# A change to a kernel

A Trainium2 kernel in raw Bass. Each change is traced through the code before it is run; then its result is given, and at the end why.

## The inputs

From the reference program:

~~~python
D_MODEL = 2048
BATCH = 1
SEQ = 512
DEPTH = 1
SB_HEADS = 16
SB_HEAD_DIM = 64
SB_WIDTH = SB_HEADS * SB_HEAD_DIM
SB_BLOCK = 128
RWKV_HEADS = 16
RWKV_HEAD_DIM = 64
RWKV_WIDTH = RWKV_HEADS * RWKV_HEAD_DIM
DECAY_LORA = 64
ICLR_LORA = 64
GATE_LORA = 160
N_SHIFT_MIX = 6
GN_EPS = 64e-5
IN_COLS = 3 * SB_WIDTH + 4 * RWKV_WIDTH + 2 * D_MODEL
IN_SPLITS = (SB_WIDTH, 2 * SB_WIDTH, 3 * SB_WIDTH,
             3 * SB_WIDTH + RWKV_WIDTH, 3 * SB_WIDTH + 2 * RWKV_WIDTH,
             3 * SB_WIDTH + 3 * RWKV_WIDTH, 3 * SB_WIDTH + 4 * RWKV_WIDTH,
             3 * SB_WIDTH + 4 * RWKV_WIDTH + D_MODEL)
PEER_HEADS = 8
PEER_TOPK = 16
N_KEYS = 128
N_EXPERTS = N_KEYS * N_KEYS
PEER_KEY_DIM = 256
PEER_CHUNK = 128
PLE_DIM = 256
LN_EPS = 1e-5
DEEPNORM_ALPHA = (2 * DEPTH) ** 0.25
DEEPNORM_BETA = (8 * DEPTH) ** -0.25
kernel_name = 'hybrid_stickbreak_rwkv7_peer_block'
~~~

The reference program's inputs, by name, type and shape:

~~~text
x: float32 [1, 512, 2048]
p: float32 [1, 1, 512, 256]
w_in: float32 [1, 2048, 11264]
rwkv_mu: float32 [1, 6, 1024]
rwkv_w0: float32 [1, 1024]
rwkv_w_lora1: float32 [1, 1024, 64]
rwkv_w_lora2: float32 [1, 64, 1024]
rwkv_a0: float32 [1, 1024]
rwkv_a_lora1: float32 [1, 1024, 64]
rwkv_a_lora2: float32 [1, 64, 1024]
rwkv_g_lora1: float32 [1, 1024, 160]
rwkv_g_lora2: float32 [1, 160, 1024]
rwkv_k_k: float32 [1, 1024]
rwkv_k_a: float32 [1, 1024]
rwkv_r_k: float32 [1, 16, 64]
rwkv_lnx_w: float32 [1, 1024]
rwkv_lnx_b: float32 [1, 1024]
w_up_a: float32 [1, 1024, 2048]
w_up_b: float32 [1, 1024, 2048]
w_o: float32 [1, 2048, 2048]
ln1_w: float32 [1, 2048]
ln1_b: float32 [1, 2048]
peer_w_q: float32 [1, 2048, 2048]
peer_sub_keys: float32 [1, 2, 128, 128]
peer_u: float32 [1, 16384, 2048]
peer_v: float32 [1, 16384, 2048]
ple_w_gate: float32 [1, 2048, 2048]
ple_w_proj: float32 [1, 256, 2048]
ln2_w: float32 [1, 2048]
ln2_b: float32 [1, 2048]
~~~

## The kernel

This version passes the check below. Parts that the changes do not touch are left out, as marked.

~~~python
import itertools
import math
from contextlib import ExitStack
import concourse.bass as bass
from concourse import mybir
P = 128
T = 512
D = 2048
KT = D // P
NB = T // P
IN_COLS = 11264
F32 = mybir.dt.float32
# ... lines 13 to 19 left out
    def sem(name):
        made.append(nc.alloc_semaphore(prefix + name))
        return made[-1]
# ... lines 23 to 27 left out
class Steps:
    def __init__(self, eng_sem, first, names):
        self.sem, self.first, self.names = eng_sem, first, names.split()
    def at(self, turn, name):
        return turn * len(self.names) + (self.first + self.names.index(name) + 1)
    def end(self, turns):
        return self.first + turns * len(self.names)
class Turn:
    def __init__(self, eng, steps, turn):
        self.eng, self.steps, self.turn, self.n = eng, steps, turn, 0
# ... lines 38 to 41 left out
    def then(self, name, ins):
        self.mark(name, ins)
        self.eng.wait_ge(self.steps.sem, self.steps.at(self.turn, name))
class Setup:
    def __init__(self, pool, sem):
        self.pool, self.sem, self.n = pool, sem, 0
# ... lines 48 to 59 left out
def split(act, dve, part, whole, hi, lo, done):
    if part == "hi":
        return act.activation(hi, whole, ACT.Copy).then_inc(done, 1)
    return dve.tensor_tensor(lo, whole, hi.bitcast(F32), ALU.subtract).then_inc(done, 1)
def product(pe, out, lhs, rhs, first, last):
# ... lines 65 to 72 stand in the diff
    return dve.transpose(out.rearrange("p c (g i) -> p g c i", i=32),
# ... lines 74 to 80 stand in the diff
    ov = proj_t.rearrange("(g b p) t -> g p b t", b=2, p=P)
    with ExitStack() as ctx:
        sem = semaphores(nc, ctx, "a_")
        def sb(name, shape, dt=F32):
            return ctx.enter_context(nc.sbuf_tensor("a_" + name, shape, dt))
        ident = sb("ident", [P, P])
        xin = sb("xin", [P, NB, D])
        u_raw = [xin[:, r, :].rearrange("p (g f) -> p g f", g=4) for r in range(2)]
        u_turn = [xin[:, 2 + r, :].rearrange("p (c e) -> p c e", e=P) for r in range(2)]
        raw = [sb(f"raw{u}", [P, KT, GW]) for u in range(2)]
# ... lines 91 to 96 left out
        raw_in = [sem(f"raw_in{u}") for u in range(2)]
# ... lines 98 to 100 left out
        u_in, u_stored = [sem(f"u_in{r}") for r in range(2)], [sem(f"u_stored{r}") for r in range(2)]
        u_turned = sem("u_turned")
        block = ctx.enter_context(nc.Block())
        uv = turn_view(expert_u)
        def looped(eng, before, step):
            before()
            with eng.Fori(0, NQ // 4 - 1) as i:
                for s in range(4):
                    step(i * 4 + s, i, s, True)
            for s in range(4):
                step(NQ - 4 + s, NQ // 4 - 1, s, s < 2)
# ... lines 112 to 115 left out
        def _(sp):
            for n in range(NB):
                sp.dma_start(xin[:, n, :], xv[:, n, :]).then_inc(x_in[n], 16)
            for u in range(2):
                sp.sem_inc(stored[u], 16)
                sp.dma_start(raw[u][:, :, :], wv[u]).then_inc(raw_in[u], 16)
# ... lines 122 to 125 left out
            def load_u(q, r):
                for z in range(4):
                    src = uv[q, z] if isinstance(q, int) else uv[bass.ds(q, 1), z].rearrange("b i g j -> (b i) g j")
                    sp.dma_start(u_raw[r][32 * z:32 * z + 32, :, :], src).then_inc(u_in[r], 16)
            def store_u(q, r):
                sp.wait_ge(u_turned, q * Q + Q)
                dst = turned_d[q] if isinstance(q, int) else \
                    turned_d[bass.ds(q, 1)].rearrange("q p c e -> (q p) c e")
                sp.dma_start(dst, u_turn[r]).then_inc(u_stored[r], 16)
            sp.wait_ge(x_turned, KT)
            for r in range(2):
                sp.sem_inc(u_stored[r], 16)
                load_u(r, r)
            with sp.Fori(0, NQ // 4 - 1) as i:
                for s in range(4):
                    if s % 2 == 0:
                        sp.wait_ge(lo_done, i * 4 + (s + 2))
                        sp.dma_start(raw[s // 2][:, :, :],
                                     wv[bass.ds(i * 2 + (2 + s // 2), 1)].rearrange("g p k c -> (g p) k c"))\
                          .then_inc(raw_in[s // 2], 16)
                    store_u(i * 4 + s, s % 2)
                    load_u(i * 4 + (s + 2), s % 2)
                    if s >= 2:
                        store(i * 2 + (s - 2), s - 2, ov[bass.ds(i * 2 + (s - 2), 1)].rearrange("g p b t -> (g p) b t"))
            for s in range(4):
                store_u(NQ - 4 + s, s % 2)
                if s < 2:
                    load_u(NQ - 2 + s, s % 2)
                else:
                    store(NQ // 2 - 4 + s, s - 2, ov[NQ // 2 - 4 + s])
            for u in range(2):
                sp.wait_ge(stored[u], 16 * (NQ // 4) + 16)
                sp.wait_ge(u_stored[u], 16 * (NQ // 2) + 16)
# ... lines 159 to 178 left out
        def halves(eng, part, copy, done):
            odd = part == "lo"
            def part_of(q, i, s):
                u, b = s // 2, s % 2
                eng.wait_ge(raw_in[u], i * 16 + 16)
# ... lines 184 to 186 left out
                split(nc.scalar, nc.vector, part, raw[u][:, :, b * P:(b + 1) * P], w[0][s][:, :, :], w[1][s][:, :, :],
                      done)
            def before():
                eng.sem_inc(out_done[odd], 2)
                for k in range(KT):
# ... lines 192 to 194 left out
                    split(nc.scalar, nc.vector, part, ps[:, k % 8, :], xt[0][:, k, :], xt[1][:, k, :],
# ... lines 196 to 198 left out
            def step(q, i, s, more):
# ... lines 200 to 205 left out
                if odd:
                    eng.wait_ge(u_in[s % 2], i * 128 + 64 * (s // 2 + 1))
                    eng.wait_ge(u_stored[s % 2], i * 32 + 16 * (s // 2 + 1))
                    for c in range(Q):
                        turn(eng, u_turn[s % 2][:, Q * c:Q * c + Q, :], u_raw[s % 2], c).then_inc(u_turned, 1)
            looped(eng, before, step)
        @block.scalar
        def _(act):
            halves(act, "hi", nc.scalar.copy, hi_done)
# ... lines 215 to 219 left out
HD = 64
W = 1024
MB = W // P
H = W // HD
# ... lines 224 to 231 left out
        def sb(name, shape, dt=F32):
            return ctx.enter_context(nc.sbuf_tensor("b_" + name, shape, dt))
        sem = semaphores(nc, ctx, "b_")
# ... lines 235 to 532 left out
def rwkv_scan(nc, ar_d, bk_t_d, g_d, v_d, decay_d, wt_d, y_d):
    with ExitStack() as ctx:
        def sb(name, shape, dt=F32):
            return ctx.enter_context(nc.sbuf_tensor("s_" + name, shape, dt))
        sem = semaphores(nc, ctx, "s_")
# ... lines 538 to 541 left out
        uv = [sb(f"uv{u}", [P, H, HD]) for u in range(2)]
# ... lines 543 to 558 left out
        X, U, Y, S = (bank_pair(n) for n in range(4))
        @block.sync
        def _(sp):
            sp.dma_start(dec[:, :, :], decay_d).then_inc(dec_in, 16)
            def load(turn, u):
                def at(d):
                    return d[turn] if isinstance(turn, int) else \
                        d[bass.ds(turn, 1)].rearrange("o p a b -> (o p) a b")
                sp.dma_start(ar[u][:, :, :], at(ar_d)).then_inc(loaded[u], 16)
                sp.dma_start(g[u][:, :, :], at(g_d)).then_inc(loaded[u], 16)
                sp.dma_start(uv[u][L:P, :, :].rearrange("s (m e) j -> s m (e j)", e=2), at(v_d)).then_inc(loaded[u], 16)
# ... lines 570 to 578 left out
        def _(pool):
            for u in range(2):
                pool.memset(uv[u][0:L, :, :], 0.0).then_inc(zeroed, 1)
            with pool.Fori(0, NC // 2 - 1) as i:
                for u in range(2):
                    pool.wait_ge(pe_.sem, pe_.at(i * 2 + u, "y1"))
                    pool.sem_inc(seq, 1)
                    pool.memset(uv[u][0:L, :, :], 0.0).then_inc(zeroed, 1)
        @block.tensor
        def _(pe):
            with pe.Fori(0, NC // 2) as i:
                for u in range(2):
# ... lines 591 to 594 left out
                    for m in range(MB):
                        pe.matmul(X[0:L, m * P:(m + 1) * P], ar[u][:, m, 0:L], state[:, m, :],
                                  start=True, stop=False, skip_group_check=True)
                        for e in range(2):
                            h = 2 * m + e
                            mm = pe.matmul(X[0:L, h * HD:(h + 1) * HD], g[u][:, h, 0:L], uv[u][:, h, :],
# ... lines 601 to 603 left out
                    for half in range(2):
                        if half == 0:
# ... lines 606 to 609 left out
                        for h in range(8 * half, 8 * half + 8):
# ... lines 611 to 613 left out
                    for half in range(2):
                        if half == 0:
# ... lines 616 to 618 left out
                        for m in range(4 * half, 4 * half + 4):
                            mm = pe.matmul(S[:, m * P:(m + 1) * P], bkt[u][:, m, :],
                                           uv[u][:, 2 * m:2 * m + 2, :].rearrange("p e j -> p (e j)"),
# ... lines 622 to 624 left out
                    for m in range(MB):
                        pe.matmul(Y[0:L, m * P:(m + 1) * P], ar[u][:, m, L:2 * L], state[:, m, :],
                                  start=True, stop=False, skip_group_check=True)
                        for e in range(2):
                            h = 2 * m + e
                            mm = pe.matmul(Y[0:L, h * HD:(h + 1) * HD], g[u][:, h, L:2 * L], uv[u][:, h, :],
# ... lines 631 to 634 left out
        def _(act):
# ... lines 636 to 639 left out
            with act.Fori(0, NC // 2) as i:
                for u in range(2):
                    c = Turn(act, ac_, i * 2 + u)
                    act.wait_ge(pe_.sem, pe_.at(c.turn, "x1"))
                    c.mark("x1", act.copy(xs[:, 8:16, :].rearrange("p h j -> p (h j)"), X[0:L, hw:2 * hw]))
                    act.wait_ge(pe_.sem, pe_.at(c.turn, "u1"))
                    c.mark("u1", act.copy(uv[u][0:L, 8:16, :].rearrange("p h j -> p (h j)"), U[0:L, hw:2 * hw]))
                    act.wait_ge(y_out[u], i * 16 + 16)
                    for half in range(2):
                        act.wait_ge(pe_.sem, pe_.at(c.turn, f"y{half}"))
                        c.mark(f"y{half}", act.copy(ys[u][:, half * hw:(half + 1) * hw],
                                                    Y[0:L, half * hw:(half + 1) * hw]))
                    act.wait_ge(ac_.sem, ac_.at(c.turn, "y1"))
# ... lines 653 to 657 left out
        def _(dve):
# ... lines 659 to 661 left out
            with dve.Fori(0, NC // 2) as i:
                for u in range(2):
# ... lines 664 to 668 left out
                    c.mark("u0", dve.tensor_copy(uv[u][0:L, 0:8, :].rearrange("p h j -> p (h j)"), U[0:L, 0:hw]))
# ... lines 670 to 681 left out
NPAIR = MB
EXP_LN_SET = 6
def attention_and_inverse(nc, proj_t, at_d, g_d, wt_d, w_in, xt):
    pv = proj_t.rearrange("(b p) t -> b p t", p=P)
    width = [T - P * j for j in range(NB)]
    at0 = [sum(width[:j]) for j in range(NB)]
    TOTAL = sum(width)
# ... lines 689 to 695 stand in the diff
        def sb(name, shape, dt=F32):
            return ctx.enter_context(nc.sbuf_tensor("d_" + name, shape, dt))
        sem = semaphores(nc, ctx, "d_")
        ident = sb("ident", [P, P])
        tri = sb("tri", [P, P])
# ... lines 701 to 710 left out
        raw = [sb(f"raw{r}", [P, KQ, P]) for r in range(RR)]
        half = [[sb(f"half{h}{r}", [P, KQ, P], F32R) for r in range(WR)] for h in range(2)]
# ... lines 713 to 722 left out
        raw_in = [sem(f"raw_in{r}") for r in range(RR)]
        piece_hi, piece_lo, piece_used, late_kept, late_stored = (
            sem(n) for n in ("piece_hi", "piece_lo", "piece_used", "late_kept", "late_stored"))
        block = ctx.enter_context(nc.Block())
        wv = w_in.rearrange("o (q k p) (n c) -> n q p (o k) c", p=P, c=P, k=KQ)
        FIRST_LATE = IN_COLS // P - LATE
# ... lines 729 to 733 left out
        BESIDE = PIECES * 5 // 6
        due = [WR + (BESIDE - WR) * sum(cost[:t + 1]) // sum(cost) for t in range(L)]
        @block.sync
        def _(sp):
# ... lines 738 to 744 left out
            def load_piece(i):
                if i >= RR:
                    sp.wait_ge(piece_lo, i - RR + 1)
                sp.dma_start(raw[i % RR][:, :, :], wv[FIRST_LATE + i // Q, i % Q]).then_inc(raw_in[i % RR], 16)
# ... lines 749 to 752 left out
            for i in range(RR):
                load_piece(i)
            inverse.load(sp)
            load(1)
            for i in range(RR, PIECES):
                load_piece(i)
                p, n = divmod(i - RR, PER_PAIR)
# ... lines 760 to 766 stand in the diff
                if i == BESIDE + RR + 1:
                    inverse.store(sp)
            store_late(LATE - 2)
            store(NPAIR - 2)
            store_late(LATE - 1)
            store(NPAIR - 1)
            for b in range(2):
                sp.wait_ge(out_stored[b], 16 * (NPAIR // 2))
            sp.wait_ge(late_stored, 16 * LATE)
            inverse.finish(sp)
        @block.gpsimd
        def _(pool):
# ... lines 779 to 784 left out
            def causal(tile, done):
                pool.affine_select(out=tile[:, :, 0:P], in_=tile[:, :, 0:P], compare_op=ALU.is_gt, fill=0.0,
                                   base=0, pattern=[[0, NB], [1, P]], channel_multiplier=-1).then_inc(done, 1)
            def first(p, e):
# ... lines 789 to 797 left out
            def second(p, e):
                pool.wait_ge(w_done[e], p + 1)
                causal(w[e], w_masked[e])
            for e in range(2):
                first(0, e)
            for p in range(NPAIR):
                for e in range(2):
                    second(p, e)
                if p + 1 < NPAIR:
                    for e in range(2):
                        first(p + 1, e)
        @block.tensor
        def _(pe):
            def scores(p, e):
# ... lines 812 to 825 left out
            def sums(p, e):
# ... lines 827 to 841 left out
            def pieces(first, count):
                for i in range(first, first + count):
# ... lines 844 to 847 left out
                    for k in range(KQ):
                        d = KQ * q + k
                        mm = product(pe, ps[:, 6 + n % 2, :], [half[h][i % WR][:, k, :] for h in range(2)],
                                     [z[:, d, :] for z in xt], d == 0, d == KT - 1)
                    mm.then_inc(piece_used, 1)
            pe.wait_ge(const, 5)
            scores(0, 0)
            scores(0, 1)
            for p in range(NPAIR):
                i = p * PER_PAIR
                for e in range(2):
                    sums(p, e)
                    pieces(i, AFTER[f"sums{e}"])
                    i += AFTER[f"sums{e}"]
                for e in range(2):
                    values(p, e)
                    if p + 1 < NPAIR:
                        scores(p + 1, e)
                    pieces(i, AFTER[f"scores{e}"])
                    i += AFTER[f"scores{e}"]
        @block.scalar
        def _(act):
# ... lines 870 to 872 left out
            def first(p, e):
# ... lines 874 to 889 left out
            def second(p, e):
                if p >= 1:
                    act.wait_ge(out_done[e], p)
                act.wait_ge(sum_done[e], p + 1)
                for j in range(NB):
                    ins = act.activation(w[e][:, j, 0:width[j]], z_of(e, j), ACT.Exp)
                ins.then_inc(w_done[e], 1)
            def third(p, e):
                if p >= 2:
                    act.wait_ge(out_stored[p % 2], 16 * (p // 2))
# ... lines 900 to 917 stand in the diff
        @block.vector
        def _(dve):
            def split_piece(i):
# ... lines 921 to 927 stand in the diff
            def keep(n):
                dve.wait_ge(piece_used, Q * n + Q)
                if n >= 1:
                    dve.wait_ge(late_stored, 16 * n)
                dve.tensor_copy(ob[:, :], ps[:, 6 + n % 2, :]).then_inc(late_kept, 1)
            def pieces(first, end):
                for i in range(first, end):
                    split_piece(i)
                    if i % Q == WR - 1 and i >= Q:
                        keep(i // Q - 1)
            pieces(0, WR)
            inverse.vector(dve, lambda t: pieces(due[t - 1], due[t]))
            pieces(due[L - 1], PIECES)
            keep(LATE - 1)
# ... lines 942 to 945 left out
def rwkv_finish(nc, y_d, cols_d, bonus_d, gate_d, yb2):
    with ExitStack() as ctx:
        def sb(name, shape, dt=F32):
            return ctx.enter_context(nc.sbuf_tensor("e_" + name, shape, dt))
        sem = semaphores(nc, ctx, "e_")
# ... lines 951 to 976 left out
        def _(dve):
# ... lines 978 to 993 left out
            def lo_of(m):
                dve.wait_ge(yb_hi, m + 1)
                split(nc.scalar, nc.vector, "lo", yb[:, m, :], yb2[0][:, m, :], yb2[1][:, m, :], yb_lo)
# ... lines 997 to 1005 left out
        def _(act):
# ... lines 1007 to 1017 left out
            for m in range(MB):
                act.wait_ge(out, 2 * m + 2)
                split(nc.scalar, nc.vector, "hi", yb[:, m, :], yb2[0][:, m, :], yb2[1][:, m, :], yb_hi)
# ... lines 1021 to 1028 left out
def mix(nc, proj_t, at_d, yb2, w_up_a, w_up_b, mixed):
    GB, GW, G = 2, 256, D // 256
    UNITS = 2 * KT
    with ExitStack() as ctx:
        def sb(name, shape, dt=F32):
            return ctx.enter_context(nc.sbuf_tensor("m_" + name, shape, dt))
        sem = semaphores(nc, ctx, "m_")
        at2 = [sb(f"at{p}", [P, MB, T], F32R) for p in range(2)]
        raw = [sb(f"raw{q}", [P, MB, GW]) for q in range(4)]
# ... lines 1038 to 1043 left out
        raw_in = [sem(f"raw_in{q}") for q in range(4)]
# ... lines 1045 to 1051 left out
        def _(sp):
            def load_w(g, s):
                q = 2 * (g % 2) + s
                sp.dma_start(raw[q][:, :, :], wv[s][g]).then_inc(raw_in[q], 16)
# ... lines 1056 to 1085 left out
        def part_of(eng, part, v):
# ... lines 1087 to 1089 left out
            eng.wait_ge(raw_in[q], 16 * (g // 2 + 1))
# ... lines 1091 to 1094 left out
            split(nc.scalar, nc.vector, part, raw[q][:, :, b * P:(b + 1) * P], w[0][v % 3][:, :, :],
                  w[1][v % 3][:, :, :], w_hi if part == "hi" else w_lo)
        @block.scalar
        def _(act):
# ... lines 1099 to 1101 left out
            part_of(act, "hi", 0)
            for k in range(MB):
                act.wait_ge(at_in[k // 4], 16)
                split(nc.scalar, nc.vector, "hi", at[k // 4][:, k % 4, :], at2[0][:, k, :], at2[1][:, k, :], at_hi)
            part_of(act, "hi", 1)
            open_gates(0)
            for j in range(KT):
                for v in (2 * j + 2, 2 * j + 3):
                    if v < UNITS:
                        part_of(act, "hi", v)
                act.wait_ge(gated, 3 * j + 3)
                split(nc.scalar, nc.vector, "hi", gt[(j // GB) % 2][:, 0, j % GB, :], mixed[0][:, j, :],
                      mixed[1][:, j, :], mixed_hi)
# ... lines 1115 to 1117 left out
        def _(dve):
            part_of(dve, "lo", 0)
            for k in range(MB):
                dve.wait_ge(at_hi, k + 1)
                split(nc.scalar, nc.vector, "lo", at[k // 4][:, k % 4, :], at2[0][:, k, :], at2[1][:, k, :], at_lo)
            part_of(dve, "lo", 1)
            def lo_of(j):
                dve.wait_ge(mixed_hi, j + 1)
                split(nc.scalar, nc.vector, "lo", gt[(j // GB) % 2][:, 0, j % GB, :], mixed[0][:, j, :],
                      mixed[1][:, j, :], mixed_lo)
# ... lines 1128 to 1143 left out
class Norm:
    def __init__(self, nc, ctx, prefix, sem, early=False):
# ... lines 1146 to 1181 left out
        act.activation(mv[:, 1:2], mv[:, 1:2], ACT.Sqrt).then_inc(self.root, 1)
    def centre(self, act, n, x):
        mv = self.mv[n % self.rings]
        act.wait_ge(self.inverted.sem, self.inverted.at(n, "less"))
        act.activation(x, x, ACT.Identity, bias=mv[:, 2:3], scale=mv[:, 1:2]).then_inc(self.centred, 1)
# ... lines 1187 to 1193 stand in the diff
    with ExitStack() as ctx:
        def sb(name, shape, dt=F32):
            return ctx.enter_context(nc.sbuf_tensor("o_" + name, shape, dt))
        sem = semaphores(nc, ctx, "o_")
        ident = sb("ident", [P, P])
        raw = [sb(f"raw{u}", [P, KQ, GW]) for u in range(3)]
# ... lines 1200 to 1218 stand in the diff
                sp.dma_start(raw[q % 3][:, :, :], wv[q // KQ, q % KQ]).then_inc(raw_in[q % 3], 16)
                if q == 2:
                    sp.dma_start(res[:, :, :], x.rearrange("o (n p) d -> p (o n) d", p=P)).then_inc(x_in, 16)
# ... lines 1222 to 1231 stand in the diff
                g, kq = divmod(q, KQ)
                pe.wait_ge(w_lo, q + 1)
                for n in range(NB):
                    j = NB * g + n
                    if kq == 0 and j >= 8:
                        pe.wait_ge(added, j - 7)
                    for k in range(KQ):
                        d = KQ * kq + k
                        mm = product(pe, ps[:, j % 8, :], [z[:, d, n * P:(n + 1) * P] for z in mixed],
# ... lines 1241 to 1254 left out
        def part_of(eng, part, q):
            eng.wait_ge(raw_in[q % 3], 16 * (q // 3 + 1))
# ... lines 1257 to 1260 left out
            split(nc.scalar, nc.vector, part, raw[q % 3][:, :, :], w[0][q % 2][:, :, :], w[1][q % 2][:, :, :],
                  w_hi if part == "hi" else w_lo)
        def turned_of(n, k):
            return (ps[:, ((n * KT + k) // 4) % 8, :].rearrange("p (i t) -> p i t", t=P),
                    *(z[:, k:k + 4, n * P:(n + 1) * P] for z in mixed))
        @block.scalar
        def _(act):
            for q in range(PIECES):
                part_of(act, "hi", q)
            def keep(n):
                for k in range(0, KT, 4):
                    act.wait_ge(turned, (n * KT + k) // 4 + 1)
                    split(nc.scalar, nc.vector, "hi", *turned_of(n, k), x2_hi)
# ... lines 1274 to 1281 left out
        def _(dve):
# ... lines 1283 to 1285 left out
            def add(g):
                for n in range(NB):
                    j = NB * g + n
                    c = slice(GW * g, GW * (g + 1))
                    dve.wait_ge(made, NB * ((g + 1) * KQ - 1) + n + 1)
                    dve.scalar_tensor_tensor(res[:, n, c], res[:, n, c], ALPHA, ps[:, j % 8, :],
                                             ALU.mult, ALU.add).then_inc(added, 1)
                if g < G - 1:
# ... lines 1294 to 1303 stand in the diff
            def keep_rest(n):
                for k in range(0, KT, 4):
                    dve.wait_ge(x2_hi, (n * KT + k) // 4 + 1)
                    split(nc.scalar, nc.vector, "lo", *turned_of(n, k), x2_lo)
            for n in range(NB):
# ... lines 1309 to 1317 left out
TOPK = 16
# ... lines 1319 to 1324 left out
FETCH = P + FEW
# ... lines 1326 to 1328 left out
def route(nc, x2, w_q, sub_keys, p_in, w_gate, w_proj, x1_d, found, gates, fetch_idx, fetch_gates, base_d, xs_d):
    GW = 256
    NJ = 2 * PH
    CW, CG, KQ, KP = 512, D // 512, 4, PD // P
    PIECE = KT // KQ + 1
    NR = CG * PIECE
    with ExitStack() as ctx:
        def sb(name, shape, dt=F32):
            return ctx.enter_context(nc.sbuf_tensor("f_" + name, shape, dt))
        sem = semaphores(nc, ctx, "f_")
# ... lines 1339 to 1341 left out
        raw = [sb(f"raw{u}", [P, KT, GW]) for u in range(2)]
# ... lines 1343 to 1352 left out
        half = sb("half", [P, 2, NB, TOPK], U32)
# ... lines 1354 to 1364 left out
        raw_in = [sem(f"raw_in{u}") for u in range(2)]
# ... lines 1366 to 1370 left out
        sm = Steps(hd.sem, hd.end(PH), "first less sum inverse gate gate_first gate_few")
# ... lines 1372 to 1375 left out
        g_hi, g_lo, piece_used, z_made, pj_made = (
            sem(n) for n in ("g_hi", "g_lo", "piece_used", "z_made", "pj_made"))
# ... lines 1378 to 1385 left out
        def part_of(eng, part, j):
            u = (j // 2) % 2
            eng.wait_ge(raw_in[u], 16 * (j // 4 + 1))
# ... lines 1389 to 1392 left out
            split(nc.scalar, nc.gpsimd, part, raw[u][:, :, (j % 2) * P:(j % 2 + 1) * P], w[0][j % 2][:, :, :],
                  w[1][j % 2][:, :, :], w_hi if part == "hi" else w_lo)
        def depth(r):
            return KP if r % PIECE == PIECE - 1 else KQ
        def raw_piece(r):
            whole = raw[(r // 2) % 2][:, :, :].rearrange("p k c -> p (k c)").rearrange("p (h k c) -> p h k c", h=2, c=CW)
# ... lines 1399 to 1401 left out
        def piece_of(eng, part, r):
# ... lines 1403 to 1405 left out
            else:
                g, kq = divmod(r - 2, PIECE)
                if kq < PIECE - 2:
                    eng.wait_ge(piece_used, (PIECE - 2) * g + kq + 1)
# ... lines 1410 to 1415 left out
            split(nc.scalar, nc.gpsimd, part, raw_piece(r), w_piece(0, r), w_piece(1, r), g_hi if part == "hi" else g_lo)
# ... lines 1417 to 1438 left out
        def _(sp):
            for g in range(NJ // 2):
                if g >= 2:
                    sp.wait_ge(w_lo, 2 * g - 2)
                sp.dma_start(raw[g % 2][:, :, :], wv[g]).then_inc(raw_in[g % 2], 16)
# ... lines 1444 to 1450 left out
            def load_x1(g):
                for n in range(NB):
                    if g >= 1:
                        sp.wait_ge(based, (g - 1) * NB + n + 1)
                    sp.dma_start(x1c[n][:, :], x1_d[n * P:(n + 1) * P, g * CW:(g + 1) * CW]).then_inc(x1c_in[n], 16)
# ... lines 1456 to 1481 left out
        def _(pe):
# ... lines 1483 to 1492 left out
            def scores(j):
# ... lines 1494 to 1515 left out
            for r in range(NR):
# ... lines 1517 to 1538 left out
                if kq < PIECE - 2:
                    mm.then_inc(piece_used, 1)
# ... lines 1541 to 1596 left out
        def _(dve):
# ... lines 1598 to 1655 left out
            sums = total[:, :, :].rearrange("p n h -> p (n h)")
            over = [P, NB * PH, TOPK]
            c.then("first", dve.tensor_copy(sums, b3[:, :, 0]))
# ... lines 1659 to 1670 left out
def gate_matrix(nc, found, gates, gate_d, grid_last, last_stored, xs_d, xs):
    QUAD = 4
    NQ = P // QUAD
# ... lines 1674 to 1676 left out
    with ExitStack() as ctx:
        def sb(name, shape, dt=F32):
            return ctx.enter_context(nc.sbuf_tensor("g_" + name, shape, dt))
        sem = semaphores(nc, ctx, "g_")
# ... lines 1681 to 1704 left out
        def _(sp):
# ... lines 1706 to 1708 left out
            for n in range(NB - 2):
                sp.wait_ge(grid_kept, NQ * (n + 1) - SKIP)
                first = FETCH - P if n == 0 else 0
                t = P * (n + 1) - FETCH
                sp.dma_start(gv[:, :, t + first:t + P], grid[n % 2][:, :, first:P]).then_inc(grid_stored[n], 16)
# ... lines 1714 to 1767 left out
        def _(dve):
# ... lines 1769 to 1771 left out
            for u in range(UNITS):
# ... lines 1773 to 1776 left out
                for i in range(QUAD):
                    t = v * QUAD + i
                    first, second, gate = (by_choice[n][:, c, t:t + 1] for c in range(3))
# ... lines 1780 to 1783 left out
def experts(nc, x1_d, xs, gate_d, last_stored, fetch_idx, fetch_gates, expert_u, turned_d, expert_v, yt, yt_last, y_fetch):
    STEPS = NKEY
    GRP, Q = 4, 4
# ... lines 1787 to 1790 left out
    AR, RR, UR, VR, WR = 7, 4, 3, 2, 3
    SLOTS = (1, 2, 3, 5, 6, 7, 9, 10, 11, 13)
    with ExitStack() as ctx:
        def sb(name, shape, dt=F32, side="left"):
            return ctx.enter_context(nc.sbuf_tensor("h_" + name, shape, dt, side=side))
        sem = semaphores(nc, ctx, "h_")
        u_raw = [sb(f"u_raw{r}", [P, D // 2]) for r in range(UR)]
        u_turn = [sb(f"u_turn{r}", [P, Q, P]) for r in range(2)]
# ... lines 1799 to 1808 left out
        u_in = [sem(f"u_in{r}") for r in range(UR)]
        v_in = [sem(f"v_in{r}") for r in range(VR)]
        gt_in = [sem(f"gt_in{r}") for r in range(2)]
        row_in = [sem(f"row_in{r}") for r in range(RR)]
        u_turned, u_hi, u_lo, h_used = sem("u_turned"), sem("u_hi"), sem("u_lo"), sem("h_used")
# ... lines 1814 to 1817 left out
        uv = turn_view(expert_u)
        u_rows, v_rows = (z.rearrange("o e d -> (o e) d") for z in (expert_u, expert_v))
        vv = expert_v.rearrange("o (b g n) (c d) -> (o g) c n b d", b=GRP, n=P, c=Q)
        last = STEPS + GRP
# ... lines 1822 to 1846 left out
        def _(sp):
            def load_u(h):
                s = h // 2
                if h >= UR:
                    sp.wait_ge(u_lo, 2 * (h - UR) + 2)
                b = block_of(s)
                half = slice(h % 2 * (Q * P // 2), (h % 2 + 1) * (Q * P // 2))
                if is_raw(s):
                    for z in range(4):
                        sp.dma_start(u_raw[h % UR][32 * z:32 * z + 32, :].rearrange("p (g f) -> p g f", g=4),
                                     uv[b, z][:, :, half]).then_inc(u_in[h % UR], 16)
                else:
                    sp.dma_start(u_raw[h % UR][:, :].rearrange("p (c e) -> p c e", e=P),
                                 turned_d[b][:, h % 2 * KT // 2:(h % 2 + 1) * KT // 2, :]).then_inc(u_in[h % UR], 16)
# ... lines 1861 to 1867 left out
            sp.dma_start(x1[0][:, :], x1_d[0:P, :]).then_inc(x1_in, 16)
            for f in range(FOLD):
                sp.dma_start(x1[1][f * FEW:(f + 1) * FEW, :], x1_d[P:FETCH, :]).then_inc(x1_in, 16)
# ... lines 1871 to 1915 left out
        def _(act):
            def u_half(s, q):
                n, h = Q * s + q, 2 * s + q // 2
                if is_raw(s):
                    act.wait_ge(u_turned, Q * raw_before[s] + q + 1)
                else:
                    act.wait_ge(u_in[h % UR], in_before[h])
                if n >= WR:
                    act.wait_ge(h_used, n - WR + 1)
                split(nc.scalar, nc.vector, "hi", u_quarter(s, q), ut[0][n % WR][:, :, :], None, u_hi)
            def v_half(s, q):
                y = Q * s + q
                act.wait_ge(v_in[s % VR], 16 * (s // VR + 1))
                if y >= WR:
                    act.wait_ge(y_made, y - WR + 1)
# ... lines 1931 to 1967 left out
        def _(dve):
            def turn_u(s, q):
                if not is_raw(s):
                    return
                h = 2 * s + q // 2
                dve.wait_ge(u_in[h % UR], in_before[h])
                if Q * s + q >= 2:
                    dve.wait_ge(u_lo, Q * s + q - 1)
                turn(dve, u_turn[q % 2][:, :, :], u_raw[h % UR][:, :].rearrange("p (g f) -> p g f", g=4), q % 2)\
                    .then_inc(u_turned, 1)
# ... lines 1978 to 1990 left out
            def hidden_rest(s):
                dve.wait_ge(a_hi, s + 1)
                split(nc.scalar, nc.vector, "lo", hid[:, :], a[0][s % AR][:, :], a[1][s % AR][:, :], a_lo)
# ... lines 1994 to 2004 left out
            def use_row(r):
                of_u, j = use(r)
                few = job(j)[0]
                dve.wait_ge(row_in[r % RR], 16 * (r // RR + 1))
                if of_u:
                    dve.tensor_tensor_reduce(rows[r % RR][:, :], rows[r % RR][:, :], x1[few][:, :], 1.0, 0.0, ALU.mult,
                                             ALU.add, acts[:, j:j + 1]).then_inc(row_used, 1)
                else:
# ... lines 2013 to 2015 left out
                    dve.scalar_tensor_tensor(y[:, :], rows[r % RR][:, :], acts[:, j:j + 1], y[:, :],
                                             ALU.mult, ALU.add).then_inc(row_used, 1)
            turn_u(0, 0)
            for q in range(WR):
                turn_u(0, q + 1)
# ... lines 2021 to 2025 left out
            for s in range(last):
                for q in range(Q):
# ... lines 2028 to 2030 left out
                    t, z = divmod(n + WR + 1, Q)
                    if t < STEPS:
                        turn_u(t, z)
# ... lines 2034 to 2037 left out
                    t, z = divmod(n + WR, Q)
                    if t < STEPS:
                        u_rest(t, z)
                    t, z = divmod(n - Q * GRP + WR, Q)
# ... lines 2042 to 2055 left out
        def _(pool):
            pool.wait_ge(last_stored, 16)
            for r in range(2 * JOBS):
                if r >= RR:
                    pool.wait_ge(row_used, r - RR + 1)
                of_u, j = use(r)
                few, c = job(j)
                pool.indirect_dma_start(rows[r % RR][:, :], None, u_rows if of_u else v_rows,
                                        bass.IndirectOffsetOnAxis(ap=fetch_idx[few][:, c:c + 1], axis=0))\
                    .then_inc(row_in[r % RR], 16)
def finish(nc, yt, yt_last, y_first, y_few, base_d, ln_w, ln_b, out_d):
    with ExitStack() as ctx:
        def sb(name, shape, dt=F32):
            return ctx.enter_context(nc.sbuf_tensor("r_" + name, shape, dt))
        sem = semaphores(nc, ctx, "r_")
        ident = sb("ident", [P, P])
        fold = sb("fold", [P, FEW])
        base = [sb(f"base{n}", [P, D]) for n in range(NB)]
        gain, shift = sb("gain", [P, D]), sb("shift", [P, D])
# ... lines 2075 to 2088 left out
        def _(sp):
            for n in range(NB):
                sp.dma_start(base[n][:, :], base_d[n * P:(n + 1) * P, :]).then_inc(base_in[n], 16)
                if n == 0:
                    sp.dma_start(gain[:, :], ln_w.partition_broadcast(P)).then_inc(ln_in, 16)
                    sp.dma_start(shift[:, :], ln_b.partition_broadcast(P)).then_inc(ln_in, 16)
# ... lines 2095 to 2140 left out
def build(nc, a, out):
    def dram(name, shape):
        return nc.dram_tensor(name, shape, F32, kind="Internal").ap()
    proj_t = dram("proj_t", [IN_COLS, T])
# ... lines 2145 to 2148 left out
    wt_d, y_d, at_d = dram("wt_d", [NC, L, H, L]), dram("y_d", [T, W]), dram("at_d", [MB, P, T])
    x1_d, base_d = dram("x1_d", [T, D]), dram("base_d", [T, D])
    xs_d, sums_d = dram("xs_d", [2, P, KT, DENSE]), dram("sums_d", [NKEY, NKEY, DENSE])
    turned_d = dram("turned_d", [TURNED, P, KT, P])
# ... lines 2153 to 2155 left out
    xt = [ctx_x.enter_context(nc.sbuf_tensor(f"xt_{p}", [P, KT, T], F32R)) for p in ("hi", "lo")]
    project_in(nc, a["x"], a["w_in"], proj_t, a["peer_u"], turned_d, xt)
# ... lines 2158 to 2163 left out
    with ExitStack() as ctx:
        widths = (("first", SEL), ("few", SEL // FOLD))
        fetch_idx = [ctx.enter_context(nc.sbuf_tensor(f"idx_{n}", [P, c], U32)) for n, c in widths]
        fetch_gates = [ctx.enter_context(nc.sbuf_tensor(f"gates_{n}", [P, c], F32)) for n, c in widths]
        with ExitStack() as ctx_choice:
            found = [ctx_choice.enter_context(nc.sbuf_tensor(f"found{i}", [P, NB, SEL], F32)) for i in range(2)]
            gates = ctx_choice.enter_context(nc.sbuf_tensor("gates", [P, NB, SEL], F32))
            with ExitStack() as ctx_mixed:
                with ExitStack() as ctx_yb:
                    yb2 = [ctx_yb.enter_context(nc.sbuf_tensor(f"yb_{p}", [P, MB, T], F32R, side="right"))
                           for p in ("hi", "lo")]
                    rwkv_finish(nc, y_d, cols_d, bonus_d, gate_d, yb2)
# ... lines 2176 to 2182 stand in the diff
            last_stored = sem("last_stored")
            xs = [ctx.enter_context(nc.sbuf_tensor(f"xs{p}", [P, KT, DENSE], F32R, side="right")) for p in range(2)]
            with nc.sbuf_tensor("grid_last", [P, NKEY, P], F32, side="right") as grid_last:
                gate_matrix(nc, found, gates, sums_d, grid_last, last_stored, xs_d, xs)
        yt = ctx.enter_context(nc.sbuf_tensor("yt", [P, KT - KEPT, DENSE], F32))
        yt_last = [ctx.enter_context(nc.sbuf_tensor(f"yt_last{i}", [P, DENSE], F32)) for i in range(KEPT)]
        y_fetch = [ctx.enter_context(nc.sbuf_tensor(f"y_{n}", [P, D], F32)) for n, _ in widths]
        experts(nc, x1_d, xs, sums_d, last_stored, fetch_idx, fetch_gates, a["peer_u"], turned_d, a["peer_v"], yt, yt_last, y_fetch)
        finish(nc, yt, yt_last, *y_fetch, base_d, a["ln2_w"], a["ln2_b"], out)
INPUTS = ["x", "p", "w_in", "rwkv_mu", "rwkv_w0", "rwkv_w_lora1", "rwkv_w_lora2", "rwkv_a0", "rwkv_a_lora1",
          "rwkv_a_lora2", "rwkv_g_lora1", "rwkv_g_lora2", "rwkv_k_k", "rwkv_k_a", "rwkv_r_k", "rwkv_lnx_w",
          "rwkv_lnx_b", "w_up_a", "w_up_b", "w_o", "ln1_w", "ln1_b", "peer_w_q", "peer_sub_keys", "peer_u",
          "peer_v", "ple_w_gate", "ple_w_proj", "ln2_w", "ln2_b"]
def kernel(**inputs):
# ... lines 2197 to 2204 left out
    out = nc.dram_tensor("out", (1, T, D), F32, kind="ExternalOutput").ap()
    build(nc, a, out)
    return run_bass_kernel_spmd(nc, [arrays], core_ids=[0]).results[0]["out"]
~~~

## The check

Each version is built for the chip and then run in the instruction-level simulator with its race detector on. The run must end, and the outputs must be finite and agree with the reference within bounds. A version can fail by a data race, a semaphore race, a deadlock, NaN or inf, wrong values, a read of memory that it has not written, or a refusal by the build. The simulator fills memory that was never written with NaN and refuses most reads of bytes that still belong to an earlier tile. The race detector takes semaphore waits and drains, with what follows from them, as order. Queue order serves between TensorE's matmuls and transposes, except in the row-tile case below; on another engine it does not order a compute instruction's write after an earlier compute instruction's read, whatever the distance. It also counts as data races, when nothing orders them, two engines on one PSUM bank and 32-partition quadrant, reads included; two matmuls from different row tiles of one tiling mode into one bank and quadrant; and two Pool instructions in which different Q7 cores both read or both write the same 16 partitions, the cores being counted from each operand's start partition. A wait on an engine's compute instruction covers its earlier compute instructions. Most reads of SBUF or PSUM bytes last written under another tensor's name are refused, padding included.

## Change 1, to the kernel above

~~~diff
--- before.py
+++ after.py
@@ -65,8 +65,9 @@
     for n, (a, b) in enumerate(((0, 0), (0, 1), (1, 0))):
         mm = pe.matmul(out, lhs[a], rhs[b], start=(first and n == 0), stop=(last and n == 2))
     return mm
-LATE = 2 * KT
-TURNED = IN_COLS // P - LATE
+LATE = KT
+EARLY = IN_COLS // P - LATE
+TURNED = EARLY + 16
 def turn_view(expert_u):
     return expert_u.rearrange("o (b g i) (a j) -> (o b) a i g j", g=4, i=32, a=4)
 def turn(dve, out, raw, q):
@@ -74,7 +75,7 @@
                          raw[:, :, q * P:(q + 1) * P].rearrange("p g (c i) -> p g c i", i=32))
 def project_in(nc, x, w_in, proj_t, expert_u, turned_d, xt):
     GW = 256
-    NQ = TURNED
+    NQ = EARLY
     Q = 4
     xv = x.rearrange("o (n p) d -> p (o n) d", p=P)
     wv = w_in.rearrange("o (k p) (g c) -> g p (o k) c", p=P, c=GW)
@@ -689,7 +690,7 @@
     KQ, Q = 4, KT // 4
     PIECES = LATE * Q
     RR, WR = 2, 3
-    AFTER = {"sums0": 3, "sums1": 3, "scores0": 5, "scores1": 5}
+    AFTER = {"sums0": 2, "sums1": 2, "scores0": 2, "scores1": 2}
     PER_PAIR = sum(AFTER.values())
     assert PER_PAIR * NPAIR == PIECES
     with ExitStack() as ctx:
@@ -760,7 +761,7 @@
                 if n == 0 and p + 2 < NPAIR and p >= 0:
                     sp.wait_ge(z_done[1], p + 1)
                     load(p + 2)
-                if n == 8 and p >= 1:
+                if n == 4 and p >= 1:
                     store(p - 1)
                 if i % Q == 0 and i >= 2 * Q:
                     store_late(i // Q - 2)
@@ -900,18 +901,31 @@
                 act.wait_ge(out_done[e], p + 1)
                 r = slice(64 * e, 64 * e + 64)
                 act.copy(oc[p % 2][r, :], ps[r, 3 * e, :]).then_inc(copied[e], 1)
+            def upper(first, end):
+                for i in range(first, min(end, PIECES)):
+                    act.wait_ge(raw_in[i % RR], 16 * (i // RR + 1))
+                    if i >= WR:
+                        act.wait_ge(piece_used, i - WR + 1)
+                    split(nc.scalar, nc.vector, "hi", raw[i % RR][:, :, :], half[0][i % WR][:, :, :],
+                          half[1][i % WR][:, :, :], piece_hi)
             act.add_instruction(mybir.InstLoadActFuncSet(
                 act_func_set_id=EXP_LN_SET, name=nc.get_next_instruction_name(),
                 engine=mybir.EngineType.Activation, ins=[], outs=[]))
             scale(0)
             first(0, 0)
             first(0, 1)
+            done = 0
             for p in range(NPAIR):
                 if p + 1 < NPAIR:
                     scale(p + 1)
-                second(p, 0)
-                second(p, 1)
+                given = p * PER_PAIR + WR
                 for e in range(2):
+                    upper(done, given)
+                    done, given = given, given + AFTER[f"sums{e}"]
+                    second(p, e)
+                for e in range(2):
+                    upper(done, given)
+                    done, given = given, given + AFTER[f"scores{e}"]
                     third(p, e)
                     if p + 1 < NPAIR:
                         first(p + 1, e)
@@ -921,7 +935,6 @@
                 dve.wait_ge(raw_in[i % RR], 16 * (i // RR + 1))
                 if i >= WR:
                     dve.wait_ge(piece_used, i - WR + 1)
-                dve.tensor_copy(half[0][i % WR][:, :, :], raw[i % RR][:, :, :]).then_inc(piece_hi, 1)
                 dve.wait_ge(piece_hi, i + 1)
                 split(nc.scalar, nc.vector, "lo", raw[i % RR][:, :, :], half[0][i % WR][:, :, :],
                       half[1][i % WR][:, :, :], piece_lo)
@@ -1187,7 +1200,7 @@
     def scalar(self, act, n, x):
         self.take_root(act, n)
         self.centre(act, n, x)
-def out_project(nc, mixed, w_o, x, ln_w, ln_b, x1_d):
+def out_project(nc, mixed, w_o, x, ln_w, ln_b, x1_d, expert_u, turned_d):
     GW, G = 512, D // 512
     KQ = 4
     PIECES = G * (KT // KQ)
@@ -1200,19 +1213,31 @@
         w = [[sb(f"w{p}{u}", [P, KQ, GW], F32R) for u in range(2)] for p in range(2)]
         res = sb("res", [P, NB, D])
         gain, shift = sb("gain", [P, D]), sb("shift", [P, D])
+        u_raw = [sb(f"u_raw{r}", [P, 4, D // 4]) for r in range(2)]
+        u_turn = sb("u_turn", [P, KT, P])
         norm = Norm(nc, ctx, "o", sem, early=True)
         ps = ctx.enter_context(nc.psum_tensor("o_ps", [P, 8, T], F32))
         const, x_in, ln_in, w_hi, w_lo = sem("const"), sem("x_in"), sem("ln_in"), sem("w_hi"), sem("w_lo")
         raw_in = [sem(f"raw_in{u}") for u in range(3)]
         made, added, turned, stored = sem("made"), sem("added"), sem("turned"), sem("stored")
         x2_hi, x2_lo = sem("x2_hi"), sem("x2_lo")
+        u_in, u_turned, u_stored = [sem(f"u_in{r}") for r in range(2)], sem("u_turned"), sem("u_stored")
         block = ctx.enter_context(nc.Block())
+        uv = turn_view(expert_u)
         wv = w_o.rearrange("o (q k p) (g c) -> g q p (o k) c", p=P, c=GW, k=KQ)
         @block.gpsimd
         def _(pool):
             Setup(pool, const).identity(ident)
         @block.sync
         def _(sp):
+            def load_u(i):
+                if i >= 2:
+                    sp.wait_ge(u_turned, 4 * (i - 1))
+                for a in range(4):
+                    sp.dma_start(u_raw[i % 2][32 * a:32 * a + 32, :, :], uv[EARLY + i, a]).then_inc(u_in[i % 2], 16)
+            def store_u(i):
+                sp.wait_ge(u_turned, 4 * i + 4)
+                sp.dma_start(turned_d[EARLY + i], u_turn[:, :, :]).then_inc(u_stored, 16)
             for q in range(PIECES):
                 if q >= 3:
                     sp.wait_ge(w_lo, q - 2)
@@ -1222,10 +1247,19 @@
                 if q == 6:
                     sp.dma_start(gain[:, :], ln_w.partition_broadcast(P)).then_inc(ln_in, 16)
                     sp.dma_start(shift[:, :], ln_b.partition_broadcast(P)).then_inc(ln_in, 16)
+                if q >= 3:
+                    store_u(q - 3)
+                if q >= 1:
+                    load_u(q - 1)
+            store_u(PIECES - 3)
+            load_u(PIECES - 1)
+            store_u(PIECES - 2)
+            store_u(PIECES - 1)
             for n in range(NB):
                 sp.wait_ge(norm.steps.sem, norm.steps.at(n, "shift"))
                 sp.dma_start(x1_d[n * P:(n + 1) * P, :], res[:, n, :]).then_inc(stored, 16)
             sp.wait_ge(stored, 16 * NB)
+            sp.wait_ge(u_stored, 16 * PIECES)
         @block.tensor
         def _(pe):
             for q in range(PIECES):
@@ -1294,10 +1328,19 @@
                     dve.wait_ge(added, NB * (g + 1))
                     for n in range(NB):
                         norm.stats_of(dve, n, g, res[:, n, :])
+            def turn_u(i):
+                dve.wait_ge(u_in[i % 2], 64 * (i // 2 + 1))
+                if i >= 1:
+                    dve.wait_ge(u_stored, 16 * i)
+                for c in range(4):
+                    turn(dve, u_turn[:, 4 * c:4 * c + 4, :], u_raw[i % 2], c).then_inc(u_turned, 1)
             for q in range(2, PIECES):
                 part_of(dve, "lo", q)
                 if q % KQ == 1:
                     add(q // KQ - 1)
+                turn_u(q - 2)
+            turn_u(PIECES - 2)
+            turn_u(PIECES - 1)
             add(G - 1)
             dve.wait_ge(added, G * NB)
             dve.wait_ge(ln_in, 32)
@@ -2176,7 +2219,8 @@
                     mixed = [ctx_mixed.enter_context(nc.sbuf_tensor(f"mixed_{p}", [P, KT, T], F32R))
                              for p in ("hi", "lo")]
                     mix(nc, proj_t, at_d, yb2, a["w_up_a"], a["w_up_b"], mixed)
-                out_project(nc, mixed, a["w_o"], a["x"], a["ln1_w"], a["ln1_b"], x1_d)
+                out_project(nc, mixed, a["w_o"], a["x"], a["ln1_w"], a["ln1_b"], x1_d, a["peer_u"],
+                            turned_d)
                 route(nc, mixed, a["peer_w_q"], a["peer_sub_keys"], a["p"], a["ple_w_gate"], a["ple_w_proj"], x1_d,
                       found, gates, fetch_idx, fetch_gates, base_d, xs_d)
             sem = semaphores(nc, ctx, "x_")
~~~

### Trace

1. The diff, hunk by hunk.
- Globals: `LATE` goes from 32 to 16 (`KT = 2048 // 128 = 16`), `EARLY = 88 - 16 = 72`, `TURNED = 72 + 16 = 88` (was 56).
- `project_in`: `NQ = 72`, which alters its loops and its final counts.
- `attention_and_inverse`: `AFTER` becomes 2, 2, 2, 2.
- SP of that block: `store(p - 1)` moves to `n == 4`.
- ACT there: a new `upper` writes `half[0]` and increments `piece_hi`; `second` and `third` are interleaved with it.
- DVE there: the hi `tensor_copy` is removed and the `piece_hi` wait stays.
- `out_project`: new `u_raw` (2), `u_turn`, `u_in`, `u_turned`, `u_stored`; SP `load_u`/`store_u`; DVE `turn_u`; a final wait; two new arguments at the call.

2. `project_in` with 72. `Fori(0, 17)` runs s = 0..3 and the tail covers q = 68..71. The w_in load inside the loop reaches `i * 2 + 2 + s // 2` = 35 at i = 16, which is the last of 36 groups of 256 columns (9216 columns). Final waits: `stored` 16*18+16 = 304 after 18 stores per buffer and one seed, and `u_stored` 16*36+16 = 592 after 36 stores and one seed. Blocks 0..71 of `turned_d` and of the columns are written. `FIRST_LATE = 88 - 16 = 72` continues exactly there. Closed.

3. Attention counts. `PIECES = 64`, `PER_PAIR = 8`, 8*8 = 64, so the assert holds. `BESIDE = 64 * 5 // 6 = 53`; `due` ends at 53 and the tail call runs 53..63. `inverse.store` comes at i = 56, inside the range 2..63. `load_piece(56)` waits `piece_lo` 55, so piece 54 is split, which DVE does only after `inverse.vector`. `store_late` runs for i = 8, 12, .., 60, giving 0..13, then 14 and 15 after the loop. Closed.

4. Does the move to `n == 4` lose or repeat a store? i = 8p + 6 for p = 1..7 gives i = 14..62 and stores 0..6; `store(NPAIR - 2)` then names 6 again. With the old numbers, i = 16p + 10 reaches 122 < 128 at p = 7 and repeats 6 as well. The body of `store` is left out. The repetition has the same place after the loop in both versions, so the change introduces nothing new there.

5. Coverage of `upper`. For p = 0 the ends are 3, 5, 7, 9; for p = 1 the first `given` is 11, continuing from done = 9. For p = 4: 35, 37, 39, 41. For p = 7: 59, 61, 63, then 65 cut to 64. All 64 pieces get one hi, and DVE's `wait_ge(piece_hi, i + 1)` has its increments.

6. Can ACT block PE in a ring? PE for pair p: sums 0, pieces 8p, 8p+1; sums 1, 8p+2, 8p+3; values 0, scores 0, 8p+4, 8p+5; values 1, scores 1, 8p+6, 8p+7.
- Before `second(p, 0)` the last hi is 8p+2, needing `piece_used` 8p: all of the preceding pair.
- Before `second(p, 1)` it is 8p+4, needing 8p+2: two pieces after sums 0, not needing `second(p, 1)`.
- Before `third(p, 0)` it is 8p+6, needing 8p+4: pieces after sums 1.
- Before `third(p, 1)` it is 8p+8, needing 8p+6: pieces after values 0 and scores 0, whose ACT parts (`second(p, 0)`, `third(p, 0)`, `scale(p + 1)`) already stand earlier.
- `first(p + 1, 1)` needs scores 1 after piece 8p+5, whose hi is done.
No ring among these.

7. SP against ACT. Piece i is loaded after `piece_lo` i - 1. At i = 2 SP waits for lo of piece 0, so for ACT's `upper(0, 3)`, behind `first(0, 0)` and `first(0, 1)`; `load(1)` precedes the loop, so `scale(1)` is served. The printed SP lines do not show `load(0)`. At i = 8p + 2 SP waits `z_done[1]` p + 1; the producer is left out, but pair p's `first(p, 1)` lies behind hi pieces up to 8p only, already loaded. `store(p - 1)` at 8p + 6 needs `third(p - 1, 1)`, also behind piece 8p. `store_late(k - 2)` at i = 4k needs `keep(k - 2)`, behind lo piece 4k - 2, which `load_piece(4k)` already waited for; its `piece_used` target is 4k - 4. Closed on the printed waits.

8. Memory order for the moved hi. ACT writes `half[0][i % 3]` after `piece_used >= i - 2`, so after PE finished piece i - 3. Did DVE also finish reading that hi? PE multiplies `half[1]`, so it must follow lo of i - 3; the exact wait is in left-out lines 844-847, unchanged. DVE waits `piece_hi` before lo, so PE's use is ordered behind ACT through DVE. `raw[i % 2]` is reloaded after lo of i - 2, which itself waited for ACT's hi read. The `raw_in` wait, 16*(i // 2 + 1), is for full counts with one load in flight per slot. Copy to F32R by `split` is the form other blocks run on ScalarE; the Trainium skill states that copy is in every activation set. Closed.

9. `out_project` operands. `uv[72 + i, a]` has shape [32, 4, 512], as does `u_raw[i % 2][32a:32a+32]`; index at most 87 of 128. `turn` with c = 0..3 takes [P, 4, 4, 32] from columns 128c and fills `u_turn[:, 4c:4c+4, :]`, so all 16 slots are written before a store. SBUF to SBUF on VectorE in 32 by 32 blocks is legal. The destination `turned_d[72 + i]` is [P, 16, 128].

10. Loops there, 16 pieces. SP: load 0 at q = 1, load 1 at q = 2; q = 3: store 0 (waits 4), load 2 (waits 4); q = 15: store 12 (52), load 14 (52); tail: store 13 (56), load 15 (56), store 14, store 15. DVE: after lo 2 turn 0; after lo 3 turn 1, needing `u_stored` 16 from store 0, which SP issues after raw 3. A middle trip, q = 9: DVE does lo 9, `add(1)`, turn 7; store 6 comes at SP q = 9, after raw 9 is issued. SP q = 10 waits `w_lo` 8, then store 7 waits turn 7, reached without raw 10 because `add(1)` needs products only through piece 7. Turn 15 needs `u_stored` 240 from store 14, which needs turn 14 only. No ring.

11. Races there. `load_u(i)` waits `u_turned` 4(i - 1), so turn i - 2 has read that slot. Turn i waits `u_stored` 16i, so the previous store has read `u_turn`; one store is in flight at a time. `u_in` is waited for at 64, 128, .., 512, with all four DMAs of a slot counted. The last wait is 16*16 = 256, ahead of the experts' reads.

12. Space in bytes per partition: mixed 65536; choices about 6144 and fetch tables under 2048 if SEL is 128 (left out); ident 512, raw 24576, w 32768, res 32768, gain and shift 16384; new 16384 + 8192 = 24576. Sum at most 205312. The Trainium skill's SBUF page gives about 208 KiB = 212992 usable, leaving about 7.5 KiB for `Norm`, whose tensors are left out but hold per-row statistics (`mv`). `yb2` closes before the call. It fits if those are small.

13. The consumers' `is_raw` and `block_of` are left out; they decide which of 128 steps read 88 stored blocks. The printed `raw_before`, `in_before` and `is_raw` uses carry no literal 56. All 88 blocks exist.

14. Weighing: no certain fault. The remaining doubts are SBUF space and the unseen block mapping. The riskiest new access is ACT's write of `half[0][i % WR]`, closed by `act.wait_ge(piece_used, i - WR + 1)`; the DVE rewrite of `u_turn` is closed by `dve.wait_ge(u_stored, 16 * i)`. The forecast is a pass.

Verdict before the run: it passes the check (chance of passing: 81 in 100).

### Result

The version failed with a data race.

~~~text
RaceCondition: Single-core race (core 0)
WRITE(at_d) without proper synchronization with prior op WRITE(at_d) that updates d_out_stored0 to 64, but this WRITE only waited on d_out_stored0 >= 48 since its last clear or decrement (200 increments before that are not counted). Both are SDMA packets (numbered per (queue, engine) ring, over the whole run, in the order their producers registered them): prior is packets on HWDGE queue of SP (qSPDynamicHW) engines 0,1,2,3,4,5,6,7,8,9,10,11,12,13,14,15 (#656 on engine 0); current is packets on HWDGE queue of SP (qSPDynamicHW) engines 0,1,2,3,4,5,6,7,8,9,10,11,12,13,14,15 (#659 on engine 0): sa [cut]
Prior Instruction I-2541 :  SP DMACopy wait:S[d_copied1]>=7 out=[dt.float32@at_d_set+393216:[[512, 128], [1, 512]]] in=[dt.float32@d_oc0_set:[[512, 128], [1, 512]]] queue=qSPDynamicHW mode=Copy oob_is_err=True cce_op=AluOpType.bypass single_packet=False ant_dge_precooked=True  update:S[d_out_stored0]+=16
Current Instruction I-2548 :  SP DMACopy wait:S[d_copied1]>=7 out=[dt.float32@at_d_set+393216:[[512, 128], [1, 512]]] in=[dt.float32@d_oc0_set:[[512, 128], [1, 512]]] queue=qSPDynamicHW mode=Copy oob_is_err=True cce_op=AluOpType.bypass single_packet=False ant_dge_precooked=True  update:S[d_out_stored0]+=16
~~~

## Trying a fix

Both SP instructions write `at_d` at offset 393216 = 6 * 65536, so `store(6)` is issued twice, as step 4 noticed: in the loop at p = 7 and as `store(NPAIR - 2)`. The prior write brings `d_out_stored0` to 64; the current one has waited for 48. The rest of the first line is cut. Before, the first issue came at i = 122, and `load_piece(125)` waited for `piece_lo` of piece 123, loaded later. The Trainium skill's DMA page says a completion increment lands after every earlier write of its engine, so that likely ordered the pair. With `n == 4` and `PER_PAIR` 8 it comes at i = 62; only piece 63 is loaded afterwards, and nothing waits for it before the repeat. A repair must issue each store once; the loop already gives 0..6, so the tail copy goes. The other printed tails repeat nothing.

~~~diff
--- before.py
+++ after.py
@@ -769,5 +769,4 @@
                     inverse.store(sp)
             store_late(LATE - 2)
-            store(NPAIR - 2)
             store_late(LATE - 1)
             store(NPAIR - 1)
~~~

The loop stores pairs 0..6 and the tail stores 7: four per buffer, so each `out_stored` ends at 64, exactly the final wait of 16 * 4, which no surplus increment can now satisfy early. Nothing printed waits for a fifth store. No memory or wait is added. The remaining risk is a fault hidden behind this one, in the new turning of blocks in `out_project` or in the unseen choice of raw blocks in `experts`; the printed counts there agree. Chance of passing: 84 in 100.

The patched version passed the check.

The run confirms that issuing each store once removes the race and hides no second fault from the check; the patched version was not run on a chip. It cures the fault: the needless copy is gone, with no order added, and the change gives up no part or overlap. A wait on `out_stored[0]` before the tail copy could also order the pair, but would keep the repeat; that a repair "must issue each store once" was therefore too strict. No run tested the hunks singly. The bodies of `store` and `store_late` are left out: the wait, slot and increment of `store` are read from the two printed instructions, and that `store_late(14)` does not wait for piece 63 is inferred.

## Why change 1 failed

By the checker's message, a second DMA write to the same bytes needs a wait that covers the first; sharing a queue is not enough. A second path also protected the old pair: `keep(30)` waits for `store_late(29)`, issued after the first copy, and likely holds back `store_late(30)`.

On a chip (not run) both copies carry identical bytes, and `store(7)`'s completion covers the repeat. Only the checker objects.

The trace in hindsight. Step 4 went wrong. It found the repeated store, then closed with "the change introduces nothing new there", on "The repetition has the same place after the loop in both versions". It assumed that what ordered the old repeat still stood between the copies, and never listed the DMAs and waits there.

The printed lines show the difference: five piece loads and two late stores formerly lay between the copies, and now one of each does. The final `out_stored[b]` target, 16 × 4 = 64, against five stores into slot 0 marks the repeat as surplus in both versions, so it does not by itself show the lost order. Step 14's "no certain fault" rested on this closure. The patched version has four stores per slot.

To carry over. When a change alters what stands between two DMA writes of the same bytes, list every DMA and wait between them in both versions and check that some wait, direct or through another engine, still covers the first write.
